# A change to a kernel

A Trainium2 kernel in Tile. Each change is traced through the code before it is run; then its result is given, and at the end why.

## The inputs

From the reference program:

~~~python
D_MODEL = 1024
BATCH = 1
SEQ = 256
DEPTH = 1
CHUNK = 64
HG_HEADS = 8
HG_DK = 64
HG_DV = 64
HG_WIDTH = HG_HEADS * HG_DK
CONV_WIDTH = 512
CONV_K = 3
N_BRANCH = 2
PEER_HEADS = 8
PEER_NKEYS = 128
PEER_N = PEER_NKEYS * PEER_NKEYS
PEER_QDIM = 256
PEER_HALF = PEER_QDIM // 2
PEER_TOPK = 16
PEER_BLOCK = 128
EPS = 1e-6
IN_SPLITS = [HG_WIDTH] * 4 + [CONV_WIDTH] * 3 + [N_BRANCH * D_MODEL]
IN_COLS = sum(IN_SPLITS)
DEPTH_2 = 2
HEAD_DIM = 64
SB_HEADS = 8
SB_WIDTH = SB_HEADS * HEAD_DIM
POOL_WINDOWS = (2, 4, 8, 16)
POOL_WIDTH = D_MODEL // 2
POOL_GROUP = POOL_WIDTH // len(POOL_WINDOWS)
EVEN_IN = 3 * SB_WIDTH + POOL_WIDTH
EVEN_MIX = SB_WIDTH + POOL_WIDTH
MOBA_HEADS = D_MODEL // HEAD_DIM
MOBA_WIDTH = MOBA_HEADS * HEAD_DIM
MOBA_BLOCK = 256
MOBA_TOPK = 3
MOBA_QCHUNK = 16
Q_BLOCK = 128
D_FF = 2816
N_EVEN = (DEPTH_2 + 1) // 2
N_ODD = DEPTH_2 // 2
RMS_EPS = 1e-6
_drawn_inputs = setup_inputs
def setup_inputs(seed=0):
    out = dict(first_inputs(seed))
    for name, value in second_inputs(seed + 1).items():
        if name != "x":
            out[name + "_2"] = value
    return out
def setup_inputs(seed=0):
    import zlib
    import numpy as np
    out = dict(_drawn_inputs(seed))
    spreads = {}
    factors = {'hg_lb_logits': 3.942, 'hg_out_norm_g': 3.575, 'norm_ffn_g': 2.842}
    for name, (base, spread) in spreads.items():
        noise = np.random.default_rng([zlib.crc32(name.encode()), seed]).standard_normal(out[name].shape)
        drawn = base * np.exp(spread * noise) if base else spread * noise
        out[name] = __import__('jax').numpy.asarray(drawn.astype(out[name].dtype))
    for name, factor in factors.items():
        out[name] = (out[name] * factor).astype(out[name].dtype)
    return out
~~~

## The kernel

This version passes the check below. Parts that the changes do not touch are left out, as marked.

~~~python
from contextlib import ExitStack
import numpy as np
import concourse.bacc as bacc
import concourse.bass as bass
import concourse.tile as tile
from concourse import mybir
from concourse.bass_utils import run_bass_kernel_spmd
F32 = mybir.dt.float32
F32R = mybir.dt.float32r
I32 = mybir.dt.int32
U32 = mybir.dt.uint32
U8 = mybir.dt.uint8
AF = mybir.ActivationFunctionType
ALU = mybir.AluOpType
AX = mybir.AxisListType
PSUM = bass.MemoryType.PSUM
DRAM = bass.MemoryType.DRAM
P = 128
D = 1024
T = 256
KD = D // P
EPS = 1e-6
CB = 8
LEVELS = (4, 8, 16, 32)
BASE = 4
NKEYS = 128
PH = 8
TOPK = 16
NZ = 32
TK = 1.2
FF = 22
NBLOCKS = 5220
NCHUNK = -(-NBLOCKS // CB)
GAINS = ("norm_mix_g", "norm_ffn_g", "norm_ffn1_2_0", "norm_mix_2_0", "norm_ffn2_2_0",
         "norm_ffn1_2_1", "norm_mix_2_1", "norm_ffn2_2_1", "norm_final_2", "norm_final_g")
VCOLS = {n: i * KD for i, n in enumerate(GAINS)}
_c = len(GAINS) * KD
for _n, _w in (("lb", 8), ("hg_g", 4), ("conv", 12), ("pscale", 4)):
    VCOLS[_n] = _c
    _c += _w
NV = _c
class Net:
    def __init__(self, tc, A, out):
        self.tc, self.nc, self.A, self.out = tc, tc.nc, A, out
        self.order = []
        self.raws, self.his, self.los = {}, {}, {}
        self.c = -1
        self.hooks = []
        self.sides = []
        self.norm_pending, self.norm_wait, self.waiting, self.first_c = False, False, [], None
        self.nz = 0
        self.sqs = None
        self.pre = self.post = None
    NRAW, NHI, NLO = 5, 4, 3
    def load_chunk(self, i):
        if i in self.raws or i >= NCHUNK:
            return
        self.raws[i] = self.rawp.tile([P, CB * P], F32, name="raw")
        self.nc.sync.dma_start(self.raws[i], self.A["w"][i])
    def split_hi(self, i):
        if i in self.his or i >= NCHUNK:
            return
        self.load_chunk(i)
        self.his[i] = self.hip.tile([P, CB * P], F32R, name="whi")
        self.nc.scalar.copy(self.his[i], self.raws[i])
    def split_lo(self, i):
        if i in self.los or i >= NCHUNK:
            return
        self.los[i] = self.lop.tile([P, CB * P], F32R, name="wlo")
        self.nc.vector.tensor_tensor(self.los[i], self.raws[i], self.his[i], op=ALU.subtract)
# ... lines 71 to 92 left out
    def run_hooks(self, c):
        while self.hooks and self.hooks[0][0] <= c:
            self.hooks.pop(0)[1]()
    def hook(self, c, fn):
        self.hooks.append((c, fn))
    def side(self, g, n=1):
        self.sides.append([g, n, 0])
    def drain_sides(self):
        for s in self.sides:
            for _ in s[0]:
                pass
        self.sides = []
    def blk(self, name, k, m, n=1):
        i = len(self.order)
        if n > 1:
            assert i % n == 0
        c, o = divmod(i, CB)
        if o == 0:
            self.boundary(c)
        for j in range(n):
            self.order.append((name, k, m + j))
        hi, lo = self.his[c], self.los[c]
        return hi[:, o * P:(o + n) * P], lo[:, o * P:(o + n) * P]
    def mm3(self, out, name, k, m, xh, xl, start, stop):
        wh, wl = self.blk(name, k, m)
        mm = self.nc.tensor.matmul
        mm(out, wh, xh, start=start, stop=False, skip_group_check=True)
        mm(out, wh, xl, start=False, stop=False, skip_group_check=True)
        mm(out, wl, xh, start=False, stop=stop, skip_group_check=True)
    def pair(self, specs, xh=None, xl=None, nk=KD, pool=None):
        xh = self.xh if xh is None else xh
        xl = self.xl if xl is None else xl
        ps = (pool or self.acc).tile([P, 2, T], F32, name="acc" if pool is None else "sm")
        for k in range(nk):
            for i, (name, m) in enumerate(specs):
                self.mm3(ps[:, i, :], name, k, m, xh[:, k, :], xl[:, k, :],
                         k == 0 and i == 0, k == nk - 1)
        return ps
    def tokmajor(self, name, m):
        mm = self.nc.tensor.matmul
        pss = [self.acc.tile([P, 512], F32, name="acc") for _ in range(2)]
        for k in range(KD):
            wh, wl = self.blk(name, k, m, 4)
            for t in range(2):
                xh = self.xh[:, k, t * P:(t + 1) * P]
                xl = self.xl[:, k, t * P:(t + 1) * P]
                mm(pss[t], xh, wh, start=(k == 0), stop=False)
                mm(pss[t], xh, wl, start=False, stop=False)
                mm(pss[t], xl, wh, start=False, stop=(k == KD - 1))
        return pss
    def units(self, us):
        for mm, ev in us:
            if self.first_c is None and self.norm_pending:
                self.first_c = self.c
            ps = mm()
            self.waiting.append(lambda ps=ps, ev=ev: ev(ps))
            if self.norm_pending and self.c - self.first_c < 4:
                continue
            if self.norm_pending:
                self.first_c = None
                self.norm_pending, self.norm_wait = False, True
                g, c = self.norm_steps(), self.c
                def step():
                    if next(g, "end") == "end":
                        self.norm_wait = False
                        self.flush()
                    else:
                        self.hook(self.c + 1, step)
                step()
            elif not self.norm_wait:
                self.flush()
    def flush(self):
        gens = [g for g in [f() for f in self.waiting] if g is not None]
        self.waiting = []
        while gens:
            gens = [g for g in gens if next(g, "end") != "end"]
    def pairs(self, specs, ev):
        return [((lambda s=s: self.pair(s)), (lambda ps, i=i: ev(i, ps))) for i, s in enumerate(specs)]
    def norm_k(self, k, g):
        xk = self.x[:, k, :]
        self.nc.scalar.activation(self.xh[:, k, :], xk, AF.Copy, scale=g[:, k:k + 1])
        self.nc.vector.scalar_tensor_tensor(self.xl[:, k, :], xk, g[:, k:k + 1], self.xh[:, k, :],
                                            op0=ALU.mult, op1=ALU.subtract)
    def stat_k(self, k):
# ... lines 177 to 181 left out
        elif k == 0:
            self.ssum = self.sqp.tile([P, T], F32, name="ssum", bufs=1)
            nc.scalar.activation(self.ssum, xk, AF.Square)
        else:
            sq = self.sqp.tile([P, T], F32, name="sq")
            nc.scalar.activation(sq, xk, AF.Square)
            nc.gpsimd.tensor_tensor(self.ssum, self.ssum, sq, op=ALU.add)
    def rsqrt_a(self, v, w, scale, mul=None):
        nc = self.nc
        s = self.small.tile([P, 4, 16], F32, name="rs")
        a, y, z, r = (s[:, i, :w] for i in range(4))
        nc.vector.tensor_scalar(a, v, scale, EPS if mul is None else 0.0, op0=ALU.mult, op1=ALU.add)
        if mul is not None:
            nc.vector.tensor_tensor(a, a, mul, op=ALU.mult)
            nc.vector.tensor_tensor(a, a, mul, op=ALU.mult)
            nc.vector.tensor_scalar(a, a, EPS, None, op0=ALU.add)
        nc.gpsimd.tensor_tensor(y, a, self.mhalf[:, :w], op=ALU.pow)
        return a, y, z, r
    def rsqrt_b(self, a, y, z, r):
        nc = self.nc
        nc.vector.tensor_tensor(z, y, y, op=ALU.mult)
        nc.vector.tensor_tensor(z, z, a, op=ALU.mult)
        nc.vector.tensor_scalar(z, z, -0.5, 1.5, op0=ALU.mult, op1=ALU.add)
        nc.vector.tensor_tensor(r, y, z, op=ALU.mult)
        return r
    def norm_steps(self):
        nc = self.nc
        ps = self.sm.tile([P, 512], F32, name="sm")
# ... lines 210 to 235 left out
    def bcast(self, ps, c):
        for t in range(2):
            self.nc.tensor.matmul(ps[:, t * P:(t + 1) * P], c[:, t:t + 1].to_broadcast([P, P]),
                                  self.ident, start=True, stop=True, skip_group_check=True)
    def norm_bcast(self):
        nc = self.nc
        ps = self.sm.tile([P, 2, T], F32, name="sm")
# ... lines 243 to 245 left out
        self.R = self.sqp.tile([P, T], F32, name="R", bufs=1)
        nc.vector.tensor_copy(self.R, ps[:, 0, :])
        self.R2 = self.R[:, None, :].to_broadcast([P, 2, T])
        if self.Rc1 is not None:
            r1 = self.sqp.tile([P, T], F32, name="r1", bufs=1)
            nc.vector.tensor_copy(r1, ps[:, 1, :])
            def rescale():
                for k in range(KD):
                    nc.vector.scalar_tensor_tensor(self.x[:, k, :], self.x[:, k, :], self.gmid[:, k:k + 1],
                                                   r1, op0=ALU.mult, op1=ALU.mult)
                    yield
            self.side(rescale())
    def mulR(self, out, ps):
        self.nc.vector.tensor_tensor(out, ps, self.R2, op=ALU.mult)
    def split(self, hi, lo, src):
        self.nc.scalar.copy(hi, src)
        self.nc.vector.tensor_tensor(lo, src, hi, op=ALU.subtract)
    def open_acc(self):
        self.accs = [self.acc.tile([P, 2, T], F32, name="acc") for _ in range(4)]
    def acc_mm(self, name, k, m, sl, start, stop):
        self.mm3(self.accs[m // 2][:, m % 2, :], name, k, m, sl[0], sl[1],
                 start and m % 2 == 0, stop)
    def finish(self, i, alpha, g):
        s = slice(2 * i, 2 * i + 2)
        self.nc.vector.scalar_tensor_tensor(self.x[:, s, :], self.accs[i], alpha, self.x[:, s, :],
                                            op0=ALU.mult, op1=ALU.add)
        if g is not None:
            for m in (2 * i, 2 * i + 1):
                self.norm_k(m, g)
        for m in range(max(0, 2 * i - 2), 2 * i if i < 3 else 8):
            self.stat_k(m)
    def out_tail(self, name, ks, sl, first, alpha, gcol):
        for i in range(KD // 2):
            for j, k in enumerate(ks):
                for m in (2 * i, 2 * i + 1):
                    self.acc_mm(name, k, m, sl(k), first and j == 0, j == len(ks) - 1)
            self.finish(i, alpha, gcol)
    def run(self, first=0, last=99):
        nc, tc = self.nc, self.tc
        pool = tc.tile_pool
        with pool(name="base", bufs=1) as base, pool(name="sqp", bufs=2) as self.sqp, \
# ... lines 287 to 293 left out
            A = self.A
            self.x = base.tile([P, KD, T], F32, name="x")
            self.xh = base.tile([P, KD, T], F32R, name="xh")
            self.xl = base.tile([P, KD, T], F32R, name="xl")
            self.vec = base.tile([P, NV], F32, name="vec")
            self.ident = base.tile([P, P], F32, name="ident")
            self.ones = base.tile([P, 1], F32, name="ones")
            self.mhalf = base.tile([P, 16], F32, name="mhalf")
            self.G = dram.tile([NKEYS * NKEYS * T, 1], F32, name="G")
# ... lines 303 to 311 left out
            self.hsel = base.tile([P, 2], F32, name="hsel")
# ... lines 313 to 326 left out
            self.gnext = base.tile([P, KD], F32, name="gnext")
            nc.gpsimd.tensor_tensor(self.gnext, self.gmid, self.gain("norm_ffn1_2_0"), op=ALU.mult)
            self.gsq = base.tile([P, KD, 2], F32, name="gsq")
# ... lines 330 to 356 left out
    def gain(self, name):
        return self.vec[:, VCOLS[name]:VCOLS[name] + KD]
    def zero_fill(self):
        n = NKEYS * NKEYS * T // NZ
        g = self.G.rearrange("(a p r c) o -> a p r (c o)", a=NZ, p=P, c=256)
        r = n // (P * 256)
        self.nc.sync.dma_start(g[self.nz], self.zero[:, None, :].to_broadcast([P, r, 256]))
        self.nz += 1
    def ffn(self, tag, gcol):
        nc = self.nc
        with self.tc.tile_pool(name="ffn" + tag, bufs=3) as wp, \
                self.tc.tile_pool(name="ffa" + tag, bufs=8) as ap:
            ah = {}
            def ev(f, ps):
                gu = wp.tile([P, 2, T], F32, name="gu")
                self.mulR(gu, ps)
                s = wp.tile([P, T], F32, name="s")
                nc.scalar.activation(s, gu[:, 0, :], AF.Silu)
                yield
                nc.vector.tensor_tensor(s, s, gu[:, 1, :], op=ALU.mult)
                hi, lo = ap.tile([P, T], F32R, name="ah"), ap.tile([P, T], F32R, name="al")
                ah[f] = (hi, lo)
                nc.scalar.copy(hi, s)
                yield
                nc.vector.tensor_tensor(lo, s, hi, op=ALU.subtract)
            def down(k):
                for m in range(KD):
                    self.acc_mm("down" + tag, k, m, ah[k], k == 0, False)
# ... lines 385 to 399 left out
    def mixer1(self, gcol):
        nc = self.nc
        V, S = nc.vector, nc.scalar
        with self.tc.tile_pool(name="m1", bufs=1) as p1, self.tc.tile_pool(name="m1t", bufs=2) as tp:
            ctx = ExitStack()
            ph = ctx.enter_context(self.tc.tile_pool(name="m1h", bufs=1))
            inner = ExitStack()
            pe = inner.enter_context(self.tc.tile_pool(name="m1e", bufs=2))
            big = lambda n, d=F32, f=4, p=p1: p.tile([P, f, T], d, name=n)
            pr, su, kk, qq = (big(n, p=ph) for n in ("pr", "su", "kk", "qq"))
            v = p1.tile([P, 2, 512], F32, name="v")
            gates = big("gates", F32, 16)
            hg, cbt = big("hg"), big("cb")
            u = p1.tile([P, 4, T + 2], F32, name="u")
            masks = p1.tile([P, len(LEVELS) + 1, P], U8, name="masks")
            E = pe.tile([P, len(LEVELS) + 4, 4, T], F32, name="E", bufs=1)
# ... lines 416 to 418 left out
            self.zero = p1.tile([P, 256], F32, name="zero")
            nc.gpsimd.memset(self.zero, 0.0)
            nc.gpsimd.memset(u[:, :, 0:2], 0.0)
            def vt(n):
                return tp.tile([P, 2, T], F32, name=n)
            def ev_f(i, ps):
                t = vt("t")
                self.mulR(t, ps)
                nc.scalar.activation(t, t, AF.Sigmoid)
                for j in range(2):
                    c = 2 * i + j
                    V.tensor_scalar(pr[:, c, :], t[:, j, :], lbt[:, 1, c:c + 1], lbt[:, 0, c:c + 1],
                                    op0=ALU.mult, op1=ALU.add)
                s = slice(2 * i, 2 * i + 2)
                V.tensor_scalar(kk[:, s, :], pr[:, s, :], -1.0, 1.0, op0=ALU.mult, op1=ALU.add)
                V.tensor_scalar(pr[:, s, :], pr[:, s, :], 2.0 ** -40, None, op0=ALU.max)
            def ev_q(i, ps):
                t = vt("t")
                self.mulR(t, ps)
                nc.scalar.activation(qq[:, 2 * i:2 * i + 2, :], t, AF.Silu)
            def ev_v(ps):
                for t in range(2):
                    nc.scalar.activation(v[:, t, :], ps[t], AF.Copy, scale=self.Rc[:, t:t + 1])
            def ev_u(i, ps):
                t = vt("t")
                self.mulR(t, ps)
                V.tensor_tensor(u[:, i, 2:], t[:, 0, :], t[:, 1, :], op=ALU.mult)
            def ev_cb(i, ps):
                self.mulR(cbt[:, 2 * i:2 * i + 2, :], ps)
            def ev_hg(i, ps):
                t = hg[:, 2 * i:2 * i + 2, :]
                self.mulR(t, ps)
                nc.scalar.activation(t, t, AF.Silu)
            def ev_gate(i, ps):
                t = gates[:, 2 * i:2 * i + 2, :]
                self.mulR(t, ps)
                nc.scalar.activation(t, t, AF.Sigmoid)
# ... lines 456 to 459 left out
            def late():
                inner.close()
                po = inner.enter_context(self.tc.tile_pool(name="m1o", bufs=1))
                for n, f in (("yah", 4), ("yal", 4), ("mh", 8), ("ml", 8)):
                    outs[n] = big(n, F32R, f, po)
# ... lines 465 to 469 left out
            def conv():
                for i in range(4):
                    y = tp.tile([P, T], F32, name="y")
                    w = lambda k: self.vec[:, cw + k * 4 + i:cw + k * 4 + i + 1]
                    V.tensor_scalar(y, u[:, i, 0:T], w(0), None, op0=ALU.mult)
                    V.scalar_tensor_tensor(y, u[:, i, 1:T + 1], w(1), y, op0=ALU.mult, op1=ALU.add)
                    yield
                    V.scalar_tensor_tensor(y, u[:, i, 2:T + 2], w(2), y, op0=ALU.mult, op1=ALU.add)
                    V.tensor_tensor(y, y, cbt[:, i, :], op=ALU.mult)
                    self.split(ybh[:, i, :], ybl[:, i, :], y)
                    yield
            self.side(conv())
            self.units(self.pairs(two(12, 2), ev_hg) + self.pairs(two(28, 8), ev_gate))
            def ev_b(i, ps):
                V.tensor_tensor(gates[:, 8 + 2 * i:10 + 2 * i, :], gates[:, 8 + 2 * i:10 + 2 * i, :], ps,
                                op=ALU.mult)
# ... lines 486 to 507 left out
    def lower_bound(self, pool):
        nc, V = self.nc, self.nc.vector
        c = VCOLS["lb"]
        l0, l1 = self.vec[:, c:c + 4], self.vec[:, c + 4:c + 8]
        lb = pool.tile([P, 4, 4], F32, name="lbt")
        e = pool.tile([P, 2, 4], F32, name="lbe")
# ... lines 514 to 522 left out
    def hgrn(self, ph, qp, E, pr, su, kk, qq, v, masks, oT, hg, late, outs):
        nc = self.nc
        V, S, G, mm = nc.vector, nc.scalar, nc.gpsimd, nc.tensor.matmul
        cols = 4 * T
        flat = lambda t: t.rearrange("p a t -> p (a t)")
        def half(t, c, which):
            return flat(t).rearrange("p (n two c) -> p n two c", two=2, c=c)[:, :, which, :]
# ... lines 530 to 535 left out
        sa = ph.tile([P, 8, T], F32, name="sa")
        sb = ph.tile([P, 8, P], F32, name="sb")
# ... lines 538 to 568 left out
        def dst(t, par):
            return sa[:, par::2, 0:P] if t == 0 else sb[:, par::2, :]
        def rows_of(x, h):
            return x[(h % 2) * 64:(h % 2) * 64 + 64, h // 2, :]
        def two_banks(shape):
            return [self.sm.tile(shape, F32, name="sm") for _ in range(2)]
        def merge(t, mask, lhs, rhs):
            ps = two_banks([P, 4, P])
            for h in range(8):
                mm(ps[h % 2][:, h // 2, :], rows_of(lhs, h)[:, t * P:(t + 1) * P],
                   rows_of(rhs, h)[:, t * P:(t + 1) * P], start=True, stop=True, skip_group_check=True)
            for par in range(2):
                V.copy_predicated(dst(t, par), masks[:, None, mask, :].to_broadcast([P, 4, P]), ps[par])
        yield
        qb, kb = (qp.tile([P, 4, T], F32, name="qk") for _ in range(2))
# ... lines 584 to 591 left out
        def make(li):
            c = levels[li]
            qk = qp.tile([P, 4, T], F32, name="qk")
            V.tensor_tensor(half(qk, c, 1), half(E[:, li], c, 1), half(qq, c, 1), op=ALU.mult)
            G.tensor_tensor(half(qk, c, 0), half(E[:, li], c, 0), half(kk, c, 0), op=ALU.mult)
            qks[li] = qk
# ... lines 598 to 627 left out
        ssq = ph.tile([P, 4, T], F32, name="ssq")
        for i in range(4):
            ps = self.sm.tile([P, 512], F32, name="sm")
            for j in range(2):
                h = 2 * i + j
                vs = slice(h * 64, h * 64 + 64)
                o = ps[j * 64:j * 64 + 64, :T]
                mm(o, v[:, 0, vs], sa[:, h, :], start=True, stop=False, skip_group_check=True)
# ... lines 636 to 639 left out
        ps = self.sm.tile([P, 512], F32, name="sm")
        for t in range(2):
            for i in range(4):
                c = t * 8 + 2 * i
                mm(ps[:, c:c + 2], ssq[:, i, t * P:(t + 1) * P], self.hsel, start=True, stop=True,
                   skip_group_check=True)
        st = self.rsqrt_a(ps[:, 0:16], 16, 1.0 / 64)
        late()
        yield 2.5
        r = self.rsqrt_b(*st)
        rx = ph.tile([P, 16, 64], F32, name="rx")
        S.copy(rx, r[:, :, None].to_broadcast([P, 16, 64]))
        yah, yal = outs["yah"], outs["yal"]
        for i in range(4):
            g = self.vec[:, VCOLS["hg_g"] + i:VCOLS["hg_g"] + i + 1]
            V.scalar_tensor_tensor(oT[:, i, :], oT[:, i, :], g, hg[:, i, :], op0=ALU.mult, op1=ALU.mult)
        yield 2.3
        for h in range(2):
            ps = self.sm.tile([P, 2, T], F32, name="sm")
            for j in range(2):
                for t in range(2):
                    c = t * 8 + 2 * (2 * h + j)
                    mm(ps[:, j, t * P:(t + 1) * P], rx[:, c:c + 2, :].rearrange("p a b -> p (a b)"),
                       self.ident, start=True, stop=True, skip_group_check=True)
            s = slice(2 * h, 2 * h + 2)
            V.tensor_tensor(oT[:, s, :], oT[:, s, :], ps, op=ALU.mult)
            S.copy(yah[:, s, :], oT[:, s, :])
            yield 1.3
            V.tensor_tensor(yal[:, s, :], oT[:, s, :], yah[:, s, :], op=ALU.subtract)
    def peer(self, gcol):
        nc = self.nc
        V, S, mm = nc.vector, nc.scalar, nc.tensor.matmul
        with self.tc.tile_pool(name="pe", bufs=1) as p1:
            acts = p1.tile([P, NKEYS, T], F32, name="acts")
            tail = acts.rearrange("p j t -> p (j t)")
            self.top = NKEYS * T
            def carve(n, dt=F32):
                self.top -= n
                a = tail[:, self.top:self.top + n]
                return a if dt == F32 else a.bitcast(dt)
            sc = carve(PH * 4 * NKEYS).rearrange("p (h t s n) -> p h t s n", h=PH, t=2, s=2)
            topk = self.topk(carve, sc)
            next(topk)
            live = self.top // T
            keys = carve(PH * 2 * NKEYS).rearrange("p (h s n) -> p h s n", h=PH, s=2)
            nc.gpsimd.dma_start(keys, self.A["keys"])
            qv = [carve(2 * T).rearrange("p (s t) -> p s t", s=2) for _ in range(3)]
            xn = carve(KD * T).rearrange("p (k t) -> p k t", k=KD)
            def normed():
                for k in range(KD):
                    g = VCOLS["norm_ffn_g"] + k
                    V.scalar_tensor_tensor(xn[:, k, :], self.x[:, k, :], self.vec[:, g:g + 1], self.R,
                                           op0=ALU.mult, op1=ALU.mult)
                    yield 0.33
# ... lines 694 to 696 left out
            def ev(h, ps):
                q = qv[h % 3]
                self.mulR(q, ps)
                def score():
                    p2 = self.sm.tile([P, 2, 2, NKEYS], F32, name="sm")
                    for t in range(2):
                        for s in range(2):
                            mm(p2[:, t, s, :], q[:, s, t * P:(t + 1) * P], keys[:, h, s, :], start=True,
                               stop=True, skip_group_check=True)
                    S.copy(sc[:, h], p2)
                self.hook(self.c + 2, score)
                if h == 0:
                    self.side(normed(), 0.6)
                    self.hook(self.c + 2, lambda: self.side(topk, TK))
            us = self.pairs([(("wq", 2 * h), ("wq", 2 * h + 1)) for h in range(PH)], ev)
            self.units(us[:-1])
            ps = us[-1][0]()
            for k in range(KD):
                self.split(self.xh[:, k, :], self.xl[:, k, :], xn[:, k, :])
            us[-1][1](ps)
            for j in range(NKEYS):
                if j % 2 == 0:
                    ps = self.acc.tile([P, 2, T], F32, name="acc")
                for k in range(KD):
                    self.mm3(ps[:, j % 2, :], "U", k, j, self.xh[:, k, :], self.xl[:, k, :],
                             k == 0 and j % 2 == 0, k == KD - 1)
                if j == live:
                    self.drain_sides()
                if j % 2 == 1:
                    def gelu(j=j, ps=ps):
                        S.activation(acts[:, j - 1:j + 1, :], ps, AF.Gelu)
                    if j < NKEYS - 1:
                        gelu()
            gv = self.G.rearrange("(j p t) o -> p j (t o)", p=P, t=T)
            gt, ws, tl = {}, {}, 4
            def gload(q):
                if q >= NKEYS // 4:
                    return
                src = gv[:, 4 * q:4 * q + 4, :]
                if q == 0:
                    bufs = [self.sqp.tile([P, T], F32, name=n, bufs=b)
                            for n, b in (("sq", 2), ("sq", 2), ("ssum", 1), ("r1", 1))]
                    for i in range(4):
                        nc.gpsimd.dma_start(bufs[i], src[:, i, :])
                        gt[i] = bufs[i]
                    return
# ... lines 743 to 746 left out
            def weigh(j):
                if j < NKEYS:
                    V.tensor_tensor(acts[:, j, :], acts[:, j, :], gt[j], op=ALU.mult)
            def hi(j):
                if j < NKEYS:
                    ws[j] = (self.xh[:, j % 8, :], self.xl[:, j % 8, :])
                    S.copy(ws[j][0], acts[:, j, :])
            def lo(j):
                if j < NKEYS:
                    V.tensor_tensor(ws[j][1], acts[:, j, :], ws[j][0], op=ALU.subtract)
            def post(c):
                j = c - c0
                lo(j + 1)
                if j % 4 == 3:
                    gload(j // 4 + 2)
                weigh(j + 2)
# ... lines 763 to 769 left out
            c0 = len(self.order) // CB
            self.pre, self.post = (lambda c: hi(c - c0 + 1)), post
            self.open_acc()
            def tail(i, js):
                for j in js:
                    for m in (2 * i, 2 * i + 1):
                        self.acc_mm("V", j, m, ws[j], j == 0, j == NKEYS - 1)
            n = NKEYS
            for j in range(n - tl):
                for i in range(4):
                    tail(i, [j])
            for j in range(n - tl, n):
                if j not in ws:
                    hi(j)
                    lo(j)
# ... lines 785 to 795 left out
            self.finish(3, 1.0, gcol)
    def topk(self, carve, sc):
        nc, tc = self.nc, self.tc
        V, S = nc.vector, nc.scalar
        iot = carve(16)
        tok = carve(2)
        nc.gpsimd.dma_start(iot, self.A["iota"])
        nc.gpsimd.dma_start(tok, self.A["tok"])
        adr = carve(PH * 2 * TOPK, I32).rearrange("p (h t k) -> p h t k", h=PH, t=2)
        gat = carve(PH * 2 * TOPK).rearrange("p (h t k) -> p h t k", h=PH, t=2)
        NB = 2
        val = [carve(64).rearrange("p (t s k) -> p t s k", t=2, s=2) for _ in range(NB)]
        idx = [carve(64, U32).rearrange("p (t s k) -> p t s k", t=2, s=2) for _ in range(NB)]
        idf = [carve(64).rearrange("p (t s k) -> p t s k", t=2, s=2) for _ in range(NB)]
# ... lines 810 to 821 left out
        for h in range(PH):
# ... lines 823 to 853 left out
            V.tensor_tensor(ohx, abf.rearrange("p t s k -> p (t s) k")[:, :, :, None]
                            .to_broadcast([P, 4, TOPK, TOPK]),
                            iot[:, None, None, :].to_broadcast([P, 4, TOPK, TOPK]), op=ALU.is_equal)
            yield 1.5
            V.tensor_tensor(ohx, ohx, idf[b].rearrange("p t s k -> p (t s) k")[:, :, None, :]
# ... lines 859 to 864 left out
            for t in range(2):
                V.tensor_scalar(adr[:, h, t, :], af[:, t, :], float(T), tok[:, t:t + 1], op0=ALU.mult,
                                op1=ALU.add)
                V.tensor_scalar(sm_[:, t:t + 1], ts[b][:, t, 0:1], -1.0, None, op0=ALU.mult)
# ... lines 869 to 875 left out
            for t in range(2):
                for k in range(TOPK):
                    d = nc.gpsimd.indirect_dma_start(
                        out=self.G, out_offset=bass.IndirectOffsetOnAxis(ap=adr[:, h, t, k:k + 1], axis=0),
                        in_=gat[:, h, t, k:k + 1], in_offset=None, compute_op=ALU.add)
# ... lines 881 to 885 left out
    def even(self, gcol):
        nc = self.nc
        V, S, G, mm = nc.vector, nc.scalar, nc.gpsimd, nc.tensor.matmul
        with self.tc.tile_pool(name="ev", bufs=1) as p1, self.tc.tile_pool(name="evt", bufs=2) as tp:
            big = lambda n, d=F32, f=4: p1.tile([P, f, T], d, name=n)
            v = p1.tile([P, 2, 512], F32, name="v")
            qk = [p1.tile([P, 2, T], F32, name=f"qk{i}") for i in range(4)]
            tri = p1.tile([P, 2, P], F32, name="tri")
            inv = big("inv")
            def consts():
                nc.gpsimd.dma_start(tri, self.A["tri"])
                nc.gpsimd.dma_start(inv, self.A["inv"])
                nc.scalar.preload_act_table_set("natural_log_exp_and_others")
            self.hook(self.c + 4, consts)
            u = p1.tile([P, 4, T + 16], F32, name="u")
            w1, w2 = p1.tile([P, T + 16], F32, name="w1"), p1.tile([P, T + 16], F32, name="w2")
            for z in (u[:, :, 0:16],):
                V.memset(z, 0.0)
# ... lines 904 to 906 left out
            plh, pll = big("plh", F32R), big("pll", F32R)
            mph, mpl = big("mph", F32R), big("mpl", F32R)
            def ev_v(ps):
                for t in range(2):
                    S.activation(v[:, t, :], ps[t], AF.Copy, scale=self.Rc[:, t:t + 1])
            def ev_qk(i, ps):
                V.scalar_tensor_tensor(qk[i][:, 0, :], ps[:, 0, :], 0.125, self.R, op0=ALU.mult,
                                       op1=ALU.mult)
                V.tensor_tensor(qk[i][:, 1, :], ps[:, 1, :], self.R, op=ALU.mult)
                self.side(attn(i))
            def causal(x):
                G.affine_select(x, x, pattern=[[1, P]], compare_op=ALU.is_gt, fill=0.0, base=0,
                                channel_multiplier=-1)
            def attn(i):
                zs, ws = [], []
                yield
                for j in range(2):
                    q, k = qk[i][j * 64:j * 64 + 64, 0, :], qk[i][j * 64:j * 64 + 64, 1, :]
                    z = self.sm.tile([P, 512], F32, name="sm")
# ... lines 926 to 928 left out
                    w = tp.tile([P, 384], F32, name="sp", bufs=4)
# ... lines 930 to 934 left out
                    causal(w[:, T:T + P])
                    ws.append(w)
                yield
                yield
                for j in range(2):
                    z, w = zs[j], ws[j]
                    mm(z[:, 0:T], tri[:, 0, :], w[:, 0:T], start=False, stop=False, skip_group_check=True)
                    mm(z[:, P:T], tri[:, 1, :], w[:, T:T + P], start=False, stop=True, skip_group_check=True)
                    mm(z[:, T:T + P], tri[:, 0, :], w[:, T:T + P], start=False, stop=True,
                       skip_group_check=True)
                    S.activation(w, z[:, 0:384], AF.Exp)
                    causal(w[:, 0:P])
                    causal(w[:, T:T + P])
                yield
                yield
                o = self.sm.tile([P, 512], F32, name="sm")
                for j in range(2):
                    w, vs = ws[j], slice((2 * i + j) * 64, (2 * i + j) * 64 + 64)
                    r = o[j * 64:j * 64 + 64, 0:T]
                    mm(r, v[:, 0, vs], w[:, 0:T], start=True, stop=False, skip_group_check=True)
                    mm(r[:, P:T], v[:, 1, vs], w[:, T:T + P], start=False, stop=True, skip_group_check=True)
                self.split(oh[:, i, :], ol[:, i, :], o[:, 0:T])
                yield
            def ev_u(i, ps):
                for j in range(2):
                    V.tensor_tensor(u[:, 2 * i + j, 16:], ps[:, j, :], self.R, op=ALU.mult)
                self.side(pooling(i), 0.7)
            def pooling(i):
                for g in (2 * i, 2 * i + 1):
                    src, bufs = u[:, g, :], [w1, w2]
                    for s in range(g + 1):
                        d = bufs[s % 2]
                        V.tensor_tensor(d[:, 16:], src[:, 16:], src[:, 16 - 2 ** s:T + 16 - 2 ** s],
                                        op=ALU.add)
                        src = d
                        yield 0.34
                    t = tp.tile([P, T], F32, name="pt")
                    V.tensor_tensor(t, src[:, 16:], inv[:, g, :], op=ALU.mult)
                    V.tensor_tensor(t, t, u[:, g, 16:], op=ALU.subtract)
                    S.copy(plh[:, g, :], t)
                    yield 0.68
                    V.tensor_tensor(pll[:, g, :], t, plh[:, g, :], op=ALU.subtract)
                    yield 0.34
            two = lambda b, n: [(("ew_in", b + 2 * i), ("ew_in", b + 2 * i + 1)) for i in range(n)]
            self.units([((lambda: self.tokmajor("ew_in", 8)), ev_v)]
                       + self.pairs(two(12, 2), ev_u)
                       + self.pairs([(("ew_in", i), ("ew_in", 4 + i)) for i in range(4)], ev_qk))
            for i in range(2):
                ps = self.acc.tile([P, 2, T], F32, name="acc")
                for j in range(2):
                    g = 2 * i + j
                    self.mm3(ps[:, j, :], "w_pool", 0, g, plh[:, g, :], pll[:, g, :], j == 0, True)
                for j in range(2):
                    g = 2 * i + j
                    t = tp.tile([P, T], F32, name="pt")
                    V.tensor_scalar(t, ps[:, j, :], self.vec[:, VCOLS["pscale"] + g:VCOLS["pscale"] + g + 1],
                                    None, op0=ALU.mult)
                    self.split(mph[:, g, :], mpl[:, g, :], t)
            self.open_acc()
            def sl(k):
                return (mph[:, k - 4, :], mpl[:, k - 4, :]) if k >= 4 else (oh[:, k, :], ol[:, k, :])
            for k in range(4, 8):
                for m in range(KD):
                    self.acc_mm("ew_out", k, m, sl(k), k == 4, False)
            self.drain_sides()
            self.out_tail("ew_out", range(4), sl, False, 1.0, gcol)
    def odd(self, gcol):
        nc = self.nc
        V, S, G, mm = nc.vector, nc.scalar, nc.gpsimd, nc.tensor.matmul
        with self.tc.tile_pool(name="od", bufs=1) as p1, self.tc.tile_pool(name="odt", bufs=2) as tp:
            v = [p1.tile([P, 2, 512], F32, name=f"v{i}") for i in range(2)]
            qk = [p1.tile([P, 2, T], F32, name=f"qk{i}") for i in range(8)]
            dist = p1.tile([P, 384], F32, name="dist")
            oh, ol = (p1.tile([P, 8, T], F32R, name=n) for n in ("oh", "ol"))
            def consts():
                nc.gpsimd.dma_start(dist, self.A["dist"])
                nc.scalar.preload_act_table_set("natural_log_exp_and_others")
            self.hook(self.c + 4, consts)
            def ev_v(i):
                def f(ps):
                    for t in range(2):
                        S.activation(v[i][:, t, :], ps[t], AF.Copy, scale=self.Rc[:, t:t + 1])
                return f
            def ev_qk(i, ps):
                self.mulR(qk[i], ps)
                self.side(attn(i))
            def attn(i):
                ws, sts = [], []
                sl2 = ((0, slice(0, P)), (1, slice(P, 384)))
                for j in range(2):
                    h = 2 * i + j
                    q, k = qk[i][j * 64:j * 64 + 64, 0, :], qk[i][j * 64:j * 64 + 64, 1, :]
                    z = self.sm.tile([P, 512], F32, name="sm")
                    mm(z[:, 0:P], q[:, 0:P], k[:, 0:P], start=True, stop=True, skip_group_check=True)
                    mm(z[:, P:P + T], q[:, P:T], k, start=True, stop=True, skip_group_check=True)
                    w = tp.tile([P, 384], F32, name="sp", bufs=4)
                    st = tp.tile([P, 8], F32, name="st", bufs=4)
                    slope = 2.0 ** (-8.0 * (h + 1) / 16)
                    V.scalar_tensor_tensor(w, dist, float(-8.0 * np.float32(slope)), z[:, 0:384],
                                           op0=ALU.mult, op1=ALU.add)
                    for t, s in sl2:
                        V.reduce_max(st[:, t:t + 1], w[:, s], axis=AX.X)
                    V.tensor_scalar(st[:, 2:4], st[:, 0:2], -0.125, None, op0=ALU.mult)
                    ws.append(w)
                    sts.append(st)
                for w, st in zip(ws, sts):
                    for t, s in sl2:
                        S.activation(w[:, s], w[:, s], AF.Exp, bias=st[:, 2 + t:3 + t], scale=0.125,
                                     accum_out=st[:, 4 + t:5 + t])
                for w, st in zip(ws, sts):
                    V.reciprocal(st[:, 6:8], st[:, 4:6])
                    for t, s in sl2:
                        G.tensor_scalar(w[:, s], w[:, s], st[:, 6 + t:7 + t], None, op0=ALU.mult)
                yield
                yield
                for j in range(2):
                    w = ws[j]
                    z = self.sm.tile([P, 512], F32, name="sm")
                    for d, s in ((0, 0), (P, P), (T, T)):
                        nc.tensor.transpose(z[:, d:d + P], w[:, s:s + P], self.ident)
                    S.copy(w, z[:, 0:384])
                yield
                yield
                o = self.sm.tile([P, 512], F32, name="sm")
                for j in range(2):
                    h = 2 * i + j
                    w, vv, vs = ws[j], v[h // 8], slice((h % 8) * 64, (h % 8) * 64 + 64)
                    r = o[j * 64:j * 64 + 64, 0:T]
                    mm(r, vv[:, 0, vs], w[:, 0:T], start=True, stop=False, skip_group_check=True)
                    mm(r[:, P:T], vv[:, 1, vs], w[:, T:T + P], start=False, stop=True, skip_group_check=True)
                self.split(oh[:, i, :], ol[:, i, :], o[:, 0:T])
                yield
            self.units([((lambda i=i: self.tokmajor("qkv", 16 + 4 * i)), ev_v(i)) for i in range(2)]
                       + self.pairs([(("qkv", i), ("qkv", 8 + i)) for i in range(8)], ev_qk))
            sl = lambda k: (oh[:, k, :], ol[:, k, :])
            self.open_acc()
            for k in range(4):
# ... lines 1072 to 1075 left out
def sources(i):
    def mat(w):
        return lambda k, m: w[k * P:(k + 1) * P, m * P:(m + 1) * P]
    s = {"w_in": mat(i["w_in"][0]), "w_branch_hg": mat(i["w_branch_hg"][0]),
         "w_branch_conv": mat(i["w_branch_conv"][0]), "w_out": mat(i["w_out"][0]),
         "wq": mat(i["peer_w_query"][0]), "V": mat(i["peer_v"][0]),
         "ew_in": mat(i["even_w_in_2"][0]), "ew_out": mat(i["even_w_out_2"][0]),
         "qkv": mat(i["odd_w_qkv_2"][0]), "w_o": mat(i["odd_w_o_2"][0])}
    u = i["peer_u"][0]
    s["U"] = lambda k, j: u[j * P:(j + 1) * P, k * P:(k + 1) * P].T
    wp = i["even_w_pool_2"][0]
    s["w_pool"] = lambda k, g: wp[g]
    for t, f in (("a", "ffn1"), ("b", "ffn2")):
        for l in range(2):
            for n in ("gate", "up", "down"):
                s[f"{n}{t}{l}"] = mat(i[f"{f}_{n}_2"][l])
    return s
def weights_of(i, order):
    src = sources({n: np.asarray(a) for n, a in i.items()})
    w = np.zeros((NCHUNK, P, CB, P), np.float32)
    for n, (name, k, m) in enumerate(order):
        w[n // CB, :, n % CB, :] = src[name](k, m)
    return w.reshape(NCHUNK, P, CB * P)
def arrays_of(i):
    i = {n: np.asarray(a) for n, a in i.items()}
    A = {"x": np.ascontiguousarray(i["x"][0].T.reshape(KD, P, T).transpose(1, 0, 2))}
    cols = lambda v: np.ascontiguousarray(v.reshape(-1, P).T)
    g = {"norm_mix_g": i["norm_mix_g"][0], "norm_ffn_g": i["norm_ffn_g"][0], "norm_final_g": i["norm_final_g"], "norm_final_2": i["norm_final_2"]}
    for n in ("norm_ffn1_2", "norm_mix_2", "norm_ffn2_2"):
        for l in range(2):
            g[f"{n}_{l}"] = i[n][l]
    vec = np.concatenate([cols(g[n]) for n in GAINS]
                         + [cols(i["hg_lb_logits"][0]), cols(i["hg_lb_logits"][1]), cols(i["hg_out_norm_g"][0])]
                         + [cols(i["conv_w"][0][k]) for k in range(3)]
                         + [cols(i["even_pool_scale_2"][0])], axis=1)
    A["vec"] = np.ascontiguousarray(vec)
    keys = np.stack([i["peer_keys1"][0], i["peer_keys2"][0]], axis=1)
# ... lines 1113 to 1126 left out
def kernel(**inputs):
    arrays = arrays_of(inputs)
    nc = bacc.Bacc("TRN2", target_bir_lowering=False, num_devices=1)
    A = {n: nc.dram_tensor("in_" + n, a.shape, mybir.dt.from_np(a.dtype), kind="ExternalInput").ap()
         for n, a in arrays.items()}
    A["w"] = nc.dram_tensor("in_w", (NCHUNK, P, CB * P), F32, kind="ExternalInput").ap()
    out = nc.dram_tensor("out_0_dram", (D, T), F32, kind="ExternalOutput").ap()
    E = mybir.EngineType
# ... lines 1135 to 1142 left out
~~~

## The check

Each version is built for the chip and then run in the instruction-level simulator with its race detector on. The run must end, and the outputs must be finite and agree with the reference within bounds. A version can fail by a data race, a semaphore race, a deadlock, NaN or inf, wrong values, a read of memory that it has not written, or a refusal by the build. The simulator fills memory that was never written with NaN and refuses most reads of bytes that still belong to an earlier tile. Tile gives a tile its slot at its first write; tiles of one tag take their slots in the order in which the code first writes them, while other ready work may be reordered; a deadlock over slots is found when the kernel is built.

## Change 1, to the kernel above

~~~diff
--- before.py
+++ after.py
@@ -947,7 +947,7 @@
                     causal(w[:, T:T + P])
                 yield
                 yield
-                o = self.sm.tile([P, 512], F32, name="sm")
+                o = self.acc.tile([P, 512], F32, name="acc")
                 for j in range(2):
                     w, vs = ws[j], slice((2 * i + j) * 64, (2 * i + j) * 64 + 64)
                     r = o[j * 64:j * 64 + 64, 0:T]
@@ -958,7 +958,7 @@
             def ev_u(i, ps):
                 for j in range(2):
                     V.tensor_tensor(u[:, 2 * i + j, 16:], ps[:, j, :], self.R, op=ALU.mult)
-                self.side(pooling(i), 0.7)
+                self.side(pooling(i), 0.8)
             def pooling(i):
                 for g in (2 * i, 2 * i + 1):
                     src, bufs = u[:, g, :], [w1, w2]
@@ -976,20 +976,25 @@
                     V.tensor_tensor(pll[:, g, :], t, plh[:, g, :], op=ALU.subtract)
                     yield 0.34
             two = lambda b, n: [(("ew_in", b + 2 * i), ("ew_in", b + 2 * i + 1)) for i in range(n)]
-            self.units([((lambda: self.tokmajor("ew_in", 8)), ev_v)]
-                       + self.pairs(two(12, 2), ev_u)
-                       + self.pairs([(("ew_in", i), ("ew_in", 4 + i)) for i in range(4)], ev_qk))
-            for i in range(2):
+            def mix(i):
                 ps = self.acc.tile([P, 2, T], F32, name="acc")
                 for j in range(2):
                     g = 2 * i + j
                     self.mm3(ps[:, j, :], "w_pool", 0, g, plh[:, g, :], pll[:, g, :], j == 0, True)
+                return ps
+            def ev_mix(i, ps):
+                t = tp.tile([P, 2, T], F32, name="mx")
+                c = VCOLS["pscale"] + 2 * i
                 for j in range(2):
-                    g = 2 * i + j
-                    t = tp.tile([P, T], F32, name="pt")
-                    V.tensor_scalar(t, ps[:, j, :], self.vec[:, VCOLS["pscale"] + g:VCOLS["pscale"] + g + 1],
-                                    None, op0=ALU.mult)
-                    self.split(mph[:, g, :], mpl[:, g, :], t)
+                    V.tensor_scalar(t[:, j, :], ps[:, j, :], self.vec[:, c + j:c + j + 1], None, op0=ALU.mult)
+                s = slice(2 * i, 2 * i + 2)
+                S.copy(mph[:, s, :], t)
+                self.hook(self.c + 1, lambda: V.tensor_tensor(mpl[:, s, :], t, mph[:, s, :], op=ALU.subtract))
+            qk_units = self.pairs([(("ew_in", i), ("ew_in", 4 + i)) for i in range(4)], ev_qk)
+            self.units([((lambda: self.tokmajor("ew_in", 8)), ev_v)]
+                       + self.pairs(two(12, 2), ev_u) + qk_units[:3]
+                       + [((lambda i=i: mix(i)), (lambda ps, i=i: ev_mix(i, ps))) for i in range(2)]
+                       + qk_units[3:])
             self.open_acc()
             def sl(k):
                 return (mph[:, k - 4, :], mpl[:, k - 4, :]) if k >= 4 else (oh[:, k, :], ol[:, k, :])
~~~

### Trace

**Step 1. Hunks in order.**
- Hunk 1: in `attn` of `even`, the output tile `o` moves from `self.sm` tag "sm" to `self.acc` tag "acc". Shape `[P, 512]` F32 is 2 KiB per partition, one bank, as before.
- Hunk 2: the rate of `pooling(i)` goes from 0.7 to 0.8.
- Hunk 3: the w_pool product becomes units `mix(i)`/`ev_mix(i)`, placed between `qk_units[:3]` and `qk_units[3:]`. It uses one acc tile per `mix`, a new tag "mx" in `tp` (`[P, 2, T]`), one `S.copy` per pair of groups into `mph`, and a hooked subtract into `mpl`.

**Step 2. Block order.** Do the weights still match? `blk` appends `(name, k, m)` to `order`, and `weights_of(i, order)` fills `w` from that list. The four w_pool blocks move ahead of the 16 blocks of qk unit 3, and the list moves with them. `tokmajor` asserts `i % n == 0` with n = 4. Moving four blocks past sixteen leaves later offsets unchanged, since the total is the same. This closes.

**Step 3. Are `plh` and `pll` written before `mix` reads them?** `pooling(1)` runs g = 2 (three adds) and g = 3 (four adds). Its yields sum to 3·0.34 + 0.68 + 0.34 = 2.04 for g = 2, and 4·0.34 + 0.68 = 2.04 before the last `pll` write of g = 3, 4.08 in all. At 0.8 per chunk that is 5.1 chunks. Units in chunks: tokmajor 8 × 4 = 32 blocks = 4 chunks, each pair 16 blocks = 2 chunks. From the end of ev_u unit 1 to `mix(0)` lie three qk pairs, 6 chunks, worth 4.8. That covers 4.08 if `ev_u(1)` is flushed when its unit ends.

The flush may be held by the norm. `norm_pending` ends after tokmajor (c − first_c = 4), and the steps then run one per chunk. The number of `norm_steps` yields and the credit rule of `boundary` are left out. A norm of at most four chunks ends by the end of ev_u unit 1. The margin is thin but positive on the printed numbers. It stays as a minor risk.

**Step 4. `ev_mix` operands.** `t` is SBUF F32, `ps[:, j, :]` is the only PSUM input of each `tensor_scalar`, and the scalar is `self.vec[:, c + j:c + j + 1]` with c = pscale + 2i, so columns 2i and 2i+1, the old g. `S.copy(mph[:, s, :], t)` writes F32R, and the subtract has two SBUF inputs starting at partition 0. All legal, and the values equal the old ones.

Is `mpl` written before its reader? The hook is due at `self.c + 1`. After `ev_mix(1)` qk unit 3 issues 16 blocks, two chunk boundaries, before `acc_mm("ew_out", 4, ...)`. `run_hooks` pops the head when its chunk is reached; both lambdas bind their own `s` and `t`, since each call of `ev_mix` has its own scope. Two "mx" slots hold the two tiles. Growth is 2 × 2 KiB = 4096 bytes per partition; the total cannot be formed from the printed lines.

**Step 5. PSUM flags of `mix` and `o`.** `mix` starts the bank with `j == 0`; j = 1 writes other columns with bits clear and so overwrites first. `o` uses partitions 0–63 for j = 0 and 64–127 for j = 1, hence different quadrants. The Trainium skill's PSUM page says a start clears the bank only on the quadrants written, so the second start leaves the first half alone. Same as on an sm bank; closed.

**Step 6. Slots of tag "acc" around `open_acc`.** Question: can `o` of a late `attn` come after the four accumulators have taken their slots?
- `open_acc` names four acc tiles; they take slots at first write. In `for k in range(4, 8): for m in range(KD)`, k = 4, m = 0, 2, 4, 6 first write `accs[0..3]`, all within the first 8 blocks.
- `attn(3)` is added by `ev_qk(3, ps)`, now the last unit, flushed just before `open_acc`. Its steps: (1) the first yield; (2) z matmuls and w; (3) an empty step; (4) tri matmuls and Exp; (5) an empty step; (6) `o`. With `self.side(attn(i))`, n = 1, about one step per chunk runs, so step 6 falls about six chunks later.
- The ew_out loop for k = 4..7 has 32 blocks, 4 chunks. So `o` of `attn(3)` is reached in `self.drain_sides()`, after `accs[0..3]` are all written.
- `attn(2)` has 4 + 16 blocks, 2.5 chunks, before `open_acc`; its step 6 also lands inside the ew_out loop, after the first eight blocks or near them.

**Step 7. Who frees a slot for that `o`?** The accumulators are read last by `finish(i, ...)`, called in `out_tail` only after `acc_mm(name, k, m, sl(k), ...)` for all k of `range(4)`. k = 3 reads `oh[:, 3, :]` and `ol[:, 3, :]`, which `self.split(oh[:, i, :], ol[:, i, :], o[:, 0:T])` writes from `o` of `attn(3)`. So: `o` needs an acc slot; the slot needs `finish(0)`; `finish(0)` needs matmuls with k = 3; these need `oh[3]`; `oh[3]` needs `o`. The cycle is closed if "acc" has four slots.

**Step 8. How many acc slots?** The pool line in `run` is left out. PSUM has 8 banks. Printed indications: `open_acc` takes exactly four; `pair` has a `pool` argument whose tiles are named "sm", a means of running pairs off the acc pool while the accumulators are open. On the sm side, even's `attn` keeps z for both heads from step 2 to step 4, and with a new `attn` every two chunks two pairs of z are near each other, which suits four sm banks. A split of 4 and 4 fits all this; five acc slots would leave sm at most three. With a fifth acc slot the late `o` tiles would rotate through it and finish. The count is not printed, so the cycle is very likely rather than certain.

**Step 9. Earlier `o` tiles.** `attn(0)` reaches step 6 while pairs are still short-lived in acc, each freed by its own `ev`; no accumulator is open. No cycle there. `attn(1)` has about 4.5 chunks before `open_acc`, so its `o` may also come late, with the same dependence through `oh[1]`.

**Step 10. Weighing.** Values, flags and the order of weights hold. The pooling margin in step 3 is a lesser doubt. The move of `o` to tag "acc" puts its slot request behind four accumulators that can only be released by work needing that same `o`; the forecast is a slot deadlock, found while building. The remaining hope for a pass is a fifth acc bank, in the left-out pool line.

Verdict before the run: it deadlocks (chance of passing: 20 in 100).

### Result

The version deadlocked.

~~~text
DeadlockException: Deadlock detected!
Tile acc_15590 (needed by I-15591, InstMatmult from kernel.py::954) is waiting for a slot of tag 'acc' (without tag= or offset=, a tile's tag is its name) of pool 'accp' (bufs=4); all of that tag's slots are held by acc_15469, acc_15470, acc_15471, acc_15472.
Tile raw_15625 (needed by I-15626, InstDMACopy from kernel.py::59) is waiting for a slot of tag 'raw' (without tag= or offset=, a tile's tag is its name) of pool 'rawp' (bufs=5); all of that tag's slots are held by raw_15382, raw_15453, raw_15489, raw_15538, raw_15588.
If the tiles on a line above must be live at the same time, raise bufs= for their tag or give some of them another tag.
  line 1140, in kernel: with tile.TileContext(nc) as tc, tc.manual_schedule(engines={E.PE, E.DVE, E.Activation, E.SP}):
~~~

## Trying a fix

Steps 6 to 8 found this fault. acc_15590 is the late `o`, wanted by the `mm` at line 954; pool accp has bufs=4, held by acc_15469 to acc_15472, the accumulators. raw_15625, at line 59, likely queues behind the same stall.

~~~diff
--- before.py
+++ after.py
@@ -948,5 +948,5 @@
                 yield
                 yield
-                o = self.acc.tile([P, 512], F32, name="acc")
+                o = self.sm.tile([P, 512], F32, name="sm")
                 for j in range(2):
                     w, vs = ws[j], slice((2 * i + j) * 64, (2 * i + j) * 64 + 64)
~~~

With `o` on tag "sm", its slot comes from tiles freed by `S.activation` or `self.split`, none of which needs `finish`, so the cycle is gone. The `mix` units and the 0.8 rate stay. The first three attentions keep their spacing and sm use from the passing kernel; the fourth only comes later. What remains is step 3's thin pooling margin, which the deadlock may have hidden, and the order of sides during the last units. Chance of passing: 83 in 100.

The patched version passed the check.

The run confirms that `o` on tag "sm" ends the slot cycle, and that the `mix` units, the hook and the 0.8 rate pass beside it; the patched version was not run on a chip. The patch cures the fault for the check. It gives up only the move of `o` to "acc". Another place is `self.drain_sides()` before `self.open_acc()`, untried, which would lose the overlap with the `ew_out` products. The patched version is the kernel with hunks 2 and 3 alone; no run tested those two apart from each other.

## Why change 1 failed

The rule, from the check's statement on slots and from the message, is that a further tile of a tag whose slots are all held waits for a release, and that the build fails when the release depends on that tile. Before the change `o` took its slot from "sm", a tag the accumulators never use, so it could be written while all four were open.

On a chip. The build stops while the instructions are being ordered, so no program exists and nothing reaches a chip.

The trace in hindsight. Step 7 decided it, with the holders fixed by step 6. Step 8 inferred four slots without the pool line, which is left out, and the message settles it. Step 7 closes the cycle through `attn(3)`. The ids point earlier: raw tiles 15489, 15538 and 15588 fall between the accumulators and 15590, so the stuck `o` is likely that of `attn(1)` or `attn(2)`, in the `ew_out` loop, which steps 6 and 9 allow. The cycle is the same through that column. Step 3's pooling margin rests on left-out credit rules; the patched version keeps the 0.8 rate and the unit order and passed, so the margin held there, though its size is not shown.

To carry over. When a tile in a deferred side routine moves to another pool tag, check whether long-lived accumulators fill that tag before the routine runs, and whether releasing them needs that routine's own output.
